# A change to a kernel

A Trainium2 kernel in raw Bass for eight cores. Each change is traced through the code before it is run; then its result is given, and at the end why.

## The inputs

From the reference program:

~~~python
D_MODEL = 1024
BATCH = 8
SEQ = 2048
DEPTH = 2
NORM_EPS = 1e-6
FFN_HALF = 0.5
D_FF = 2816
A_HEAD_DIM = 64
A_WIDTH = D_MODEL // 2
A_HEADS = A_WIDTH // A_HEAD_DIM
W_LORA = 64
A_LORA = 64
G_LORA = 128
GN_EPS = 64e-5
A_PROJ = 3 * A_WIDTH + W_LORA + A_LORA + G_LORA
A_SPLITS = (A_WIDTH, 2 * A_WIDTH, 3 * A_WIDTH, 3 * A_WIDTH + W_LORA,
            3 * A_WIDTH + W_LORA + A_LORA)
B_WIDTH = D_MODEL // 2
B_BLOCKS = 8
B_BLOCK_DIM = B_WIDTH // B_BLOCKS
CONV_WIDTH = 4
LRU_C = 8.0
IN_PROJ = A_PROJ + 2 * B_WIDTH
C_HEAD_DIM = 64
C_HEADS = D_MODEL // C_HEAD_DIM
C_WIDTH = C_HEADS * C_HEAD_DIM
Q_BLOCK = 128
def setup_inputs(seed: int = 0) -> dict:
    key = jax.random.key(seed)
    keys = iter(jax.random.split(key, 64))
    f32 = jnp.float32
    def nrm(shape, scale):
        return scale * jax.random.normal(next(keys), shape, f32)
    def gain(n):
        return 1.0 + nrm((n,), 0.05)
    def ffn_params(prefix, d):
        d[prefix + "_pre_g"] = gain(D_MODEL)
        d[prefix + "_post_g"] = gain(D_MODEL)
        d[prefix + "_w_in"] = nrm((D_MODEL, 2 * D_FF), D_MODEL ** -0.5)
        d[prefix + "_w_out"] = nrm((D_FF, D_MODEL), D_FF ** -0.5)
    d = {"x": nrm((BATCH, SEQ, D_MODEL), 1.0)}
    ffn_params("l0_ffn1", d)
    d["l0_mix_pre_g"] = gain(D_MODEL)
    d["l0_mix_post_g"] = gain(D_MODEL)
    d["l0_w_in"] = nrm((D_MODEL, IN_PROJ), D_MODEL ** -0.5)
    d["l0_mu"] = jax.random.uniform(next(keys), (A_PROJ,), f32, 0.0, 1.0)
    d["l0_w0"] = jnp.linspace(-6.0, -1.0, A_WIDTH, dtype=f32) + nrm((A_WIDTH,), 0.1)
    d["l0_w2"] = nrm((W_LORA, A_WIDTH), 0.1)
    d["l0_a0"] = nrm((A_WIDTH,), 0.1)
    d["l0_a2"] = nrm((A_LORA, A_WIDTH), A_LORA ** -0.5)
    d["l0_g2"] = nrm((G_LORA, A_WIDTH), G_LORA ** -0.5)
    d["l0_k_k"] = 0.85 + nrm((A_WIDTH,), 0.02)
    d["l0_k_a"] = 1.0 + nrm((A_WIDTH,), 0.02)
    d["l0_r_k"] = nrm((A_HEADS, A_HEAD_DIM), 0.1)
    d["l0_lnx_g"] = gain(A_WIDTH)
    d["l0_lnx_b"] = nrm((A_WIDTH,), 0.02)
    d["l0_conv_w"] = nrm((CONV_WIDTH, B_WIDTH), CONV_WIDTH ** -0.5)
    d["l0_conv_b"] = nrm((B_WIDTH,), 0.02)
    d["l0_gate_a_w"] = nrm((B_BLOCKS, B_BLOCK_DIM, B_BLOCK_DIM), B_BLOCK_DIM ** -0.5)
    d["l0_gate_a_b"] = nrm((B_WIDTH,), 0.02)
    d["l0_gate_x_w"] = nrm((B_BLOCKS, B_BLOCK_DIM, B_BLOCK_DIM), B_BLOCK_DIM ** -0.5)
    d["l0_gate_x_b"] = nrm((B_WIDTH,), 0.02)
    a_pow = jax.random.uniform(next(keys), (B_WIDTH,), f32, 0.9, 0.999) ** (1.0 / LRU_C)
    d["l0_lambda"] = jnp.log(a_pow) - jnp.log1p(-a_pow)
    d["l0_w_out"] = nrm((A_WIDTH + B_WIDTH, D_MODEL), (A_WIDTH + B_WIDTH) ** -0.5)
    ffn_params("l0_ffn2", d)
    ffn_params("l1_ffn1", d)
    d["l1_mix_pre_g"] = gain(D_MODEL)
    d["l1_mix_post_g"] = gain(D_MODEL)
    d["l1_w_qkv"] = nrm((D_MODEL, 3 * C_WIDTH), D_MODEL ** -0.5)
    d["l1_w_out"] = nrm((C_WIDTH, D_MODEL), C_WIDTH ** -0.5)
    ffn_params("l1_ffn2", d)
    return d
~~~

## The kernel

This version passes the check below. Parts that the changes do not touch are left out, as marked.

~~~python
import math
from contextlib import ExitStack
import numpy as np
import concourse.bass as bass
import concourse.mybir as mybir
from concourse.bass_utils import run_bass_kernel_spmd
F32 = mybir.dt.float32
BF16 = mybir.dt.bfloat16
AF = mybir.ActivationFunctionType
ALU = mybir.AluOpType
AX = mybir.AxisListType
SEQ = 2048
DM = 1024
DFF = 2816
NJ = 22
NORM_EPS = 1e-6
GN_EPS = 64e-5
NEG_EXP_HALF = -0.6065306597126334
N_CORES = 8
HS = (slice(0, 64), slice(64, 128))
class Sig:
    def __init__(self, name, sem, known):
        self.name, self.sem, self.known = name, sem, known
        self.n, self.at = 0, {}
    def inc(self, key, by=1):
        self.n += by
        self.at[key] = self.n
        return self.sem, by
    def __call__(self, key):
        return self.sem, (1 if self.known is None else self.known[key])
class Sigs:
    def __init__(self, nc, es, known):
        self.nc, self.es, self.known, self.all = nc, es, known, {}
    def __call__(self, name):
        if name not in self.all:
            sem = self.es.enter_context(self.nc.semaphore("s_" + name))
            self.all[name] = Sig(name, sem, None if self.known is None else self.known[name])
        return self.all[name]
class Eng:
    def __init__(self, e):
        self.e, self.past = e, {}
    def wait_ge(self, sem, value):
        if self.past.get(sem.name, 0) < value:
            self.past[sem.name] = value
            self.e.wait_ge(sem, value)
class Background:
    def __init__(self, out):
        self.out, self.q = out, []
    def add(self, chain, period=2):
        self.q.append([chain, period, period])
    def step(self, item):
        for st in item[0]:
            if st is None:
                return
            self.out.append(st)
        self.q.remove(item)
    def tick(self):
        for item in list(self.q):
            item[2] -= 1
            if item[2] <= 0:
                item[2] = item[1]
                self.step(item)
    def drain(self):
        while self.q:
            for item in list(self.q):
                self.step(item)
def ffn_order(k, ffns):
    out = []
    bg = Background(out)
    jobs = [2 * f + b for f in ffns for b in range(2)]
    def pre(ji):
        for sb in range(2):
            n = k.norm("ht", (ji, sb))
            yield ("sq", n, "x", (ji, sb))
            yield None
            yield ("stat", n)
            yield None
            yield ("std", n)
            yield None
            yield ("ht", n, ji, sb, 0)
            yield None
            yield ("ht", n, ji, sb, 1)
    def post(ji):
        for sb in range(2):
            n = k.norm("post", (("f", ji, sb), 7))
            yield ("sq", n, "y", (ji, sb))
            yield None
            yield ("stat", n)
            yield None
            yield ("std", n)
            yield None
            for d2 in range(4):
                if d2 > 0:
                    yield None
                yield ("post", n, ji, sb, d2)
# ... lines 96 to 114 left out
    return out
def up_index(ji, g, jj, sb):
    return ((ji * 2 + g) * 11 + jj) * 2 + sb
def down_index(ji, g, dc, sb):
    return ((ji * 2 + g) * 8 + dc) * 2 + sb
def act_square(k, n, src):
    if n >= 2:
        k.act.wait_ge(*k.s("stat")(n - 2))
    k.nc.scalar.activation(out=k.SQ[n % 2][:, :, :], in_=src, func=AF.Square).then_inc(*k.s("sq").inc(n))
def pe_stat(k, n):
    k.pe.wait_ge(*k.s("sq")(n))
    if n >= 2:
        k.pe.wait_ge(*k.s("std")(n - 2))
    for kc in range(8):
        mm = k.nc.tensor.matmul(k.PS[6 + n % 2][:, :], lhsT=k.ones_m[:, :], rhs=k.SQ[n % 2][:, kc, :],
                                start=(kc == 0), stop=(kc == 7))
    mm.then_inc(*k.s("stat").inc(n))
def act_std(k, n):
    k.act.wait_ge(*k.s("stat")(n))
    if n >= 2:
        k.act.wait_ge(*k.s(k.RSTD_USE[n - 2][0])(k.RSTD_USE[n - 2][1]))
    k.nc.scalar.activation(out=k.RSTD[n % 2][:, :], in_=k.PS[6 + n % 2][:, :], func=AF.Ln,
                           bias=k.eps[:, 0:1]).then_inc(*k.s("std").inc(n))
    k.act.wait_ge(*k.s("std")(n))
    k.nc.scalar.activation(out=k.RSTD[n % 2][:, :], in_=k.RSTD[n % 2][:, :], func=AF.Exp,
                           scale=-0.5).then_inc(*k.s("rstd").inc(n))
def pool_ffn(k, order):
    for st in order:
# ... lines 143 to 158 left out
def pe_ffn(k, order):
    pe, mm = k.pe, k.nc.tensor.matmul
    for st in order:
        if st[0] == "stat":
            pe_stat(k, st[1])
        elif st[0] == "up":
# ... lines 165 to 175 left out
            if i >= 2:
                pe.wait_ge(*k.s("gated")(i - 2))
            for kc in range(8):
                m = mm(k.PS[2 + i % 2][:, :], lhsT=win[:, kc, 128:256], rhs=ht[:, kc, cols],
                       start=(kc == 0), stop=(kc == 7))
            m.then_inc(*k.s("upm").inc(i))
        elif st[0] == "down":
# ... lines 183 to 186 left out
            pe.wait_ge(*k.s(f"wout{(q // 2) % 3}")(q // 2))
            pe.wait_ge(*k.s("gated")(up_index(ji, g, 10, sb)))
            if q >= 2 and ((q - 2) // 16) % 2 == 0:
                pe.wait_ge(*k.s("ycopy")(q - 2))
# ... lines 191 to 196 left out
def act_ffn(k, order):
    act, nc = k.act, k.nc
    for st in order:
# ... lines 200 to 213 left out
        elif st[0] == "up":
            i = up_index(*st[1:])
            act.wait_ge(*k.s("gate")(i))
            if i >= 2:
                act.wait_ge(*k.s("gated")(i - 2))
            nc.scalar.activation(out=k.SG[i % 2][:, :], in_=k.PS[i % 2][:, :],
                                 func=AF.Silu).then_inc(*k.s("silu").inc(i))
# ... lines 221 to 228 left out
def dve_ffn(k, order):
    dve, nc = k.dve, k.nc
    for st in order:
# ... lines 232 to 245 left out
        elif st[0] == "up":
# ... lines 247 to 253 left out
            nc.vector.tensor_tensor(out=k.ACTT[:, jj, sb * 512:(sb + 1) * 512], in0=k.SG[i % 2][:, :],
                                    in1=k.PS[2 + i % 2][:, :], op=ALU.mult).then_inc(*k.s("gated").inc(i))
        elif st[0] == "down" and st[2] == 1:
            _, ji, g, dc, sb = st
# ... lines 258 to 271 left out
def dve_post(k, n, yt, cols, tok, gi, d2, key, done, done_key):
    for dc in (2 * d2, 2 * d2 + 1):
        v = k.nc.vector.scalar_tensor_tensor(
            out=yt[:, dc, cols], in0=yt[:, dc, cols], scalar=k.gains[:, gi, dc:dc + 1],
            in1=k.RSTD[n % 2][:, :], op0=ALU.mult, op1=ALU.mult)
        v.then_inc(*k.s("post").inc((key, dc)))
    for dc in (2 * d2, 2 * d2 + 1):
        k.dve.wait_ge(*k.s("post")((key, dc)))
        v = k.nc.vector.tensor_tensor(out=k.XT[:, dc, tok:tok + 512], in0=k.XT[:, dc, tok:tok + 512],
                                      in1=yt[:, dc, cols], op=ALU.add)
    v.then_inc(*done.inc(done_key))
LRU_STEPS = ((("xb0", 0), -0.10), (("xb0", 1), -0.10), (("xb0", 2), -0.10), (("xb0", 3), -0.10),
# ... lines 284 to 303 left out
    for st, tb, c in out:
        if st in ("px", "pg", "lo"):
# ... lines 306 to 312 left out
def sp_spill(k):
    for tb in range(4):
        cols = slice(tb * 512, (tb + 1) * 512)
        for d2 in range(4):
            k.sp.wait_ge(*k.s("xadd")((tb // 2, tb % 2, d2)))
            for kc in (2 * d2, 2 * d2 + 1):
                k.nc.sync.dma_start(out=k.spill[:, kc, cols], in_=k.XT[:, kc, cols]
                                    ).then_inc(*k.s(f"spill{tb}").inc("all", 16))
def sp_lru(k):
    nc = k.nc
    nc.sync.dma_start(out=k.PL, in_=k.D["l0_pl"][:, :].rearrange("p (c n) -> p c n", c=4)).then_inc(*k.s("pl").inc(0, 16))
    nc.sync.dma_start(out=k.PH[:, :, :], in_=k.D["l0_ph"][:, :].rearrange("p (h n) -> p h n", h=4)
                      ).then_inc(*k.s("ph").inc(0, 16))
    nc.sync.dma_start(out=k.MUL[:, :], in_=k.D["l0_mul"][:, :]).then_inc(*k.s("mul").inc(0, 16))
    nc.sync.dma_start(out=k.LNG[:, :, :], in_=k.D["l0_lnx"][:, :].rearrange("p (n c) -> p n c", n=2)
                      ).then_inc(*k.s("lnx").inc(0, 16))
    nc.sync.wait_ge(*k.s("lnx")(0))
def pool_lru(k, order):
# ... lines 331 to 339 left out
    nc.gpsimd.dma_start(out=k.WA2[64:128, :], in_=k.D["l0_a2"][:, :]).then_inc(*k.s("a2").inc(0, 16))
    nc.gpsimd.dma_start(out=k.G2[:, :], in_=k.D["l0_g2"][:, :]).then_inc(*k.s("g2").inc(0, 16))
    for hs in HS:
        for dst, pat, cmp_, cm in ((k.M512, [[0, 8], [1, 64]], ALU.is_gt, 0), (k.MUS, [[0, 8], [1, 64]], ALU.is_gt, -1),
# ... lines 344 to 350 left out
    for hp in range(3):
        nc.gpsimd.dma_start(out=k.WH[hp], in_=k.D["l0_w_hp"][hp].rearrange("p (kc n) -> p kc n", kc=8)
                            ).then_inc(*k.s(f"wh{hp}").inc(0, 16))
    for st, tb, c in order:
# ... lines 355 to 371 left out
def pe_lru(k, order):
    pe, mm = k.pe, k.nc.tensor.matmul
    def to_bank(key):
        b, emptied = k.LFILL[key]
        if emptied is not None:
            pe.wait_ge(*k.s(emptied[0])(emptied[1]))
        return k.PS[b]
    for st, tb, c in order:
# ... lines 380 to 382 left out
        elif st in ("px", "pg"):
# ... lines 384 to 398 left out
        elif st == "xcb":
# ... lines 400 to 402 left out
            bank = to_bank(("ga", tb, c))
            mm(bank[:, :], lhsT=k.GAW[:, c, :], rhs=k.XCb[c], start=True, stop=True).then_inc(*k.s(f"lp{c}").inc((tb, "ga")))
            bank = to_bank(("gx", tb, c))
            mm(bank[:, :], lhsT=k.GXW[:, c, :], rhs=k.XCb[c], start=True, stop=True).then_inc(*k.s(f"lp{c}").inc((tb, "gx")))
def act_lru(k, order):
    act, f, oa, ov = k.act, k.nc.scalar.activation, k.s("oa"), k.s("ov")
    for st, tb, c in order:
        lp, la, lv, lg = (k.s(f"{x}{c % 4}") for x in ("lp", "la", "lv", "lg"))
        t = k.L[c % 4]
        bank = lambda name: k.PS[k.LFILL[(name, tb, c)][0]][:, :]
# ... lines 413 to 474 left out
    for st, tb, c in order:
# ... lines 476 to 544 left out
def dve_const(k):
# ... lines 546 to 554 left out
    v.memset(k.BLK[0:64, 0:64], 1.0)
    v.memset(k.BLK[64:128, 64:128], 1.0).then_inc(*ov.inc("blk"))
    dve.wait_ge(*ov("blk"))
    v.tensor_scalar(out=k.BLKM[:, :], in0=k.BLK[:, :], scalar1=1.0 / 64, scalar2=None, op0=ALU.mult)
    for hp in range(4):
# ... lines 560 to 562 left out
    for hp in range(4):
# ... lines 564 to 572 left out
    bg = Background(out)
    def chain(tb):
        n = k.norm("post", (("o", m, tb), 7))
        yield ("sq", n, tb)
        yield None
        yield ("stat", n)
        yield None
        yield ("std", n)
        yield None
        for d2 in range(4):
            if d2 > 0:
                yield None
            yield ("post", n, tb, d2)
    for tb in range(4):
        for dc in range(8):
# ... lines 588 to 593 left out
def pe_outproj(k, m, order):
    pe, mm = k.pe, k.nc.tensor.matmul
    for st in order:
        if st[0] == "stat":
            pe_stat(k, st[1])
        elif st[0] == "proj":
# ... lines 600 to 604 left out
            for kc in range(8):
                v = mm(k.PS[4 + i % 2][:, :], lhsT=k.WO[:, kc, dc * 128:(dc + 1) * 128],
                       rhs=k.OT[:, kc, tb * 512:(tb + 1) * 512], start=(kc == 0), stop=(kc == 7))
            v.then_inc(*k.s("oproj").inc(i))
def act_outproj(k, m, order):
    act = k.act
    for st in order:
# ... lines 612 to 617 left out
        elif st[0] == "proj":
            _, tb, dc = st
            i = (m * 4 + tb) * 8 + dc
            act.wait_ge(*k.s("oproj")(i))
            if tb >= 2:
                act.wait_ge(*k.s("oadd")((m, tb - 2, dc // 2)))
            k.nc.scalar.activation(out=k.YTO[tb % 2][:, dc, :], in_=k.PS[4 + i % 2][:, :],
                                   func=AF.Copy).then_inc(*k.s("oy").inc(i))
def dve_outproj(k, m, order):
    for st in order:
        if st[0] == "post":
            _, n, tb, d2 = st
            k.dve.wait_ge(*k.s("rstd")(n))
            if m == 0:
                k.dve.wait_ge(*k.s(f"xback{tb}")("all"))
            dve_post(k, n, k.YTO[tb % 2], slice(0, 512), tb * 512, k.GMIX[m] + 1, d2, ("o", m, tb),
                     k.s("oadd"), (m, tb, d2))
AUNITS = [(g, hp, kt) for g in range(4) for hp in range(8) for kt in range(4 * g + 3, -1, -1)]
AFIRST = {(g, hp): AUNITS.index((g, hp, 4 * g + 3)) for g in range(4) for hp in range(8)}
ALAST = {(g, hp): AUNITS.index((g, hp, 0)) for g in range(4) for hp in range(8)}
NW = 5
def mixer1_order(k):
    out = []
    bg = Background(out)
    k.ASQ_ON = {}
    def norm(what, g, use, on):
        k.AN_USE.append(use)
        n = len(k.AN_USE) - 1
        k.ASQ_ON[n] = on
        return n, [("asq", n, what, g, on), None, ("astat", n), None, ("arstd", n, g), None]
    def pre(g):
        n, steps = norm("x", g, ("aht", g), "act" if g == 0 else "pool")
        yield from steps
        for half in range(2):
            yield ("aht", n, g, half)
            yield None
        for blk in range(4):
            for tp in range(2):
                yield ("pv", g, blk, tp)
                yield None
        for hp in range(8):
            yield ("pk", g, hp)
            yield None
            yield ("pq", g, hp)
            yield None
    def post(g):
        on = "act" if g == 3 else "pool"
        for dc in range(8):
            yield ("oproj", g, dc)
            yield None
        n, steps = norm("y", g, ("apost", (g, 7)), on)
        yield from steps
        for d2 in range(4):
            yield ("apost", n, g, d2)
            yield None
    def ffn(g):
        on = "act" if g == 3 else "pool"
        n, steps = norm("x2", g, ("fht", g), on)
        yield from steps
        for half in range(2):
            yield ("fht", n, g, half)
            yield None
        for half in range(2):
            late = None
            for jj in range(11):
                for kind in ("fg", "fu"):
                    if late is not None:
                        yield (late[0] + "e",) + late[1:]
                    late = (kind, g, half, jj)
                    yield late
                    yield None
            yield (late[0] + "e",) + late[1:]
            for dc in range(8):
                yield ("fd", g, half, dc)
                yield None
        n, steps = norm("y2", g, ("fpost", (g, 7)), on)
        yield from steps
        for d2 in range(4):
            yield ("fpost", n, g, d2)
            yield None
    def window(g):
        if g > 0:
            yield from post(g - 1)
            yield from ffn(g - 1)
        if g < 3:
            yield from pre(g + 1)
    bg.add(pre(0))
    bg.drain()
    out.extend([("kv", 0, 0), ("kv", 0, 1), ("qk", 0)])
    for i in range(len(AUNITS) + 2):
        if i + 1 < len(AUNITS):
# ... lines 709 to 711 left out
            out.append(("qk", i + 1))
        if i < len(AUNITS):
            out.append(("e", i))
        if i >= 2:
            out.append(("av", i - 2))
            g, hp, kt = AUNITS[i - 2]
            if kt == 0:
                out.append(("otev", g, hp))
                if hp == 7 and g < 3:
                    bg.add(window(g + 1), 1)
                if (g, hp) != (3, 6) and (g, hp) != (3, 7):
                    g2, hp2 = (g, hp + 2) if hp < 6 else (g + 1, hp - 6)
                    if hp2 < 2 and ("pq", g2, 7) not in out:
                        bg.drain()
                    out.append(("kv", g2, hp2))
        if i == 0:
            bg.add(window(0), 1)
        bg.tick()
        if i < len(AUNITS):
            out.extend([("ln", i), ("tri", i), ("acc", i)])
            g = AUNITS[i][0]
            if g == 1 or (g == 2 and i % 2 == 0):
                bg.tick()
        if 1 <= i <= len(AUNITS):
            out.append(("att", i - 1))
    bg.drain()
    bg.add(post(3))
    bg.drain()
    bg.add(ffn(3))
    bg.drain()
    k.WAT, done = {}, []
    for st in out:
        key = weight_of(st)
        if key is not None:
            if key not in k.WAT:
                k.WAT[key] = len(k.WAT)
                done.append(None)
            done[k.WAT[key]] = st
    with_loads, of = [("ld", i, key, None) for key, i in k.WAT.items() if i < NW], list(k.WAT)
    for st in out:
        with_loads.append(st)
        key = weight_of(st)
# ... lines 754 to 756 left out
    k.ABANK, emptied = {}, {}
    free, n = [7], 0
    for st in with_loads:
# ... lines 760 to 762 left out
        if st[0] in ("pv", "pk", "pq", "oproj", "astat", "fg", "fu", "fd"):
# ... lines 764 to 771 left out
def weight_of(st):
    return {"pv": lambda: ("wv", st[1], st[2]), "pk": lambda: ("wqk", st[1], st[2]), "pq": lambda: ("wqk", st[1], st[2]),
            "oproj": lambda: ("wo", st[1], st[2]), "fg": lambda: ("win", st[1], st[2] * 11 + st[3]),
            "fu": lambda: ("win", st[1], st[2] * 11 + st[3]),
            "fd": lambda: ("wout", st[1], st[2], st[3])}.get(st[0], lambda: None)()
def aunit(i):
    g, hp, kt = AUNITS[i]
    d = kt - 4 * g
    return g, hp, kt, d, max(d, 0) * 128
def sp_mixer1(k, order):
    sp, nc = k.sp, k.nc
    for st in order:
        if st[0] == "pk":
            _, g, hp = st
            i = g * 8 + hp
            sp.wait_ge(*k.s("pkev")((g, hp)))
            nc.sync.dma_start(out=k.kdram[hp, :, g * 512:(g + 1) * 512], in_=k.KST[i % 2][:, :]
                              ).then_inc(*k.s(f"kst{i % 2}").inc(i, 16))
        elif st[0] == "pv":
            _, g, blk, tp = st
            i = (g * 4 + blk) * 2 + tp
            sp.wait_ge(*k.s("pvev")((g, blk, tp)))
            for tt in range(2):
                nc.sync.dma_start(out=k.vdram[2 * blk:2 * blk + 2, :, 4 * g + 2 * tp + tt, :].rearrange("h p c -> p h c"),
                                  in_=k.VST[i % 2][:, tt, :].rearrange("p (h c) -> p h c", h=2)
                                  ).then_inc(*k.s(f"vst{i % 2}").inc(i, 16))
        elif st[0] == "kv":
            _, g, hp = st
            slot, j = hp % 2, g * 8 + hp
            if j >= 2:
                sp.wait_ge(*k.s("av")(ALAST[((j - 2) // 8, (j - 2) % 8)]))
            sp.wait_ge(*k.s(f"kst{j % 2}")(j))
            for tp in range(2):
                i = (g * 4 + hp // 2) * 2 + tp
                sp.wait_ge(*k.s(f"vst{i % 2}")(i))
            nc.sync.dma_start(out=k.KB[slot][:, 0:(g + 1) * 512], in_=k.kdram[hp, :, 0:(g + 1) * 512]
                              ).then_inc(*k.s(f"kld{slot}").inc(j, 16))
            nc.sync.dma_start(out=k.VB[slot][:, 0:4 * g + 4, :], in_=k.vdram[hp, :, 0:4 * g + 4, :]
                              ).then_inc(*k.s(f"vld{slot}").inc(j, 16))
        elif st[0] == "fpost":
            _, _, g, d2 = st
            cols = slice(g * 512, (g + 1) * 512)
            sp.wait_ge(*k.s("fadd")((g, d2)))
            for kc in (2 * d2, 2 * d2 + 1):
                nc.sync.dma_start(out=k.outT[kc * 128:(kc + 1) * 128, cols], in_=k.XT[:, kc, cols]
                                  ).then_inc(*k.s("out").inc("all", 16))
    sp.wait_ge(*k.s("out")("all"))
def pool_mixer1(k, order):
# ... lines 820 to 823 left out
    for st in order:
# ... lines 825 to 839 left out
        elif st[0] == "asq" and st[4] == "pool":
            _, n, what, g, _ = st
            pool.wait_ge(*k.s("astat")(n - 1))
            asq_wait(k, pool, what, g)
            src = k.XT[:, :, g * 512:(g + 1) * 512] if what[0] == "x" else k.YT1[:, :, :]
            for kc in range(8):
                v = nc.gpsimd.tensor_tensor(out=k.ASQ[:, kc, :], in0=src[:, kc, :], in1=src[:, kc, :], op=ALU.mult)
            v.then_inc(*k.s("asq_pool").inc(n))
def asq_wait(k, eng, what, g):
    if what == "x2":
        eng.wait_ge(*k.s("aadd")((g, 3)))
    elif what == "y":
        eng.wait_ge(*k.s("aoprojev")((g, 7)))
    elif what == "y2":
        eng.wait_ge(*k.s("fdev")((g, 1, 7)))
def pe_mixer1(k, order):
    pe, mm = k.pe, k.nc.tensor.matmul
    for st in order:
        kind = st[0]
        if st in k.ABANK:
# ... lines 860 to 867 left out
        if kind == "astat":
            n = st[1]
            pe.wait_ge(*k.s("asq_" + k.ASQ_ON[n])(n))
            for kc in range(8):
                m = mm(bank, lhsT=k.ones_m[:, :], rhs=k.ASQ[:, kc, :], start=(kc == 0), stop=(kc == 7))
            m.then_inc(*k.s("astat").inc(n))
        elif kind == "pv":
            _, g, blk, tp = st
            pe.wait_ge(*k.s("aht")(g))
            for tt in range(2):
                tok = (2 * tp + tt) * 128
                for kc in range(8):
                    m = mm(bank[:, tt * 256:(tt + 1) * 256], lhsT=k.HTQ[:, kc, tok:tok + 128], rhs=w[:, kc, :],
                           start=(kc == 0), stop=(kc == 7))
            m.then_inc(*k.s("pv").inc(st[1:]))
        elif kind in ("pk", "pq"):
            c0 = 0 if kind == "pq" else 128
# ... lines 885 to 894 left out
        elif kind in ("fg", "fu"):
# ... lines 896 to 900 left out
        elif kind == "fd":
            _, g, half, dc = st
            wo = k.W[n % NW][:, 0:1408].rearrange("p (kc c) -> p kc c", kc=11)
            pe.wait_ge(*k.s("factt")((g, half, 10)))
            for jj in range(11):
                m = mm(bank, lhsT=wo[:, jj, :], rhs=k.ACTQ[:, jj, :], start=(jj == 0), stop=(jj == 10))
            m.then_inc(*k.s("fd").inc(st[1:]))
        elif kind == "qk":
            i = st[1]
# ... lines 910 to 954 left out
def act_mixer1(k, order):
    act, f = k.act, k.nc.scalar.activation
    for st in order:
        kind = st[0]
        if kind == "asq" and st[4] == "act":
            _, n, what, g, _ = st
            if n > 0:
                act.wait_ge(*k.s("astat")(n - 1))
            asq_wait(k, act, what, g)
            f(out=k.ASQ[:, :, :], in_=k.XT[:, :, g * 512:(g + 1) * 512] if what[0] == "x" else k.YT1[:, :, :],
              func=AF.Square).then_inc(*k.s("asq_act").inc(n))
        elif kind == "arstd":
            n = st[1]
            act.wait_ge(*k.s("astat")(n))
            if n >= 1:
                act.wait_ge(*k.s(k.AN_USE[n - 1][0])(k.AN_USE[n - 1][1]))
            f(out=k.ARSTD[:, :], in_=k.P8[:, k.ABANK[("astat", n)][0], :], func=AF.Ln,
              bias=k.eps[:, 0:1]).then_inc(*k.s("arms").inc(n))
            act.wait_ge(*k.s("arms")(n))
            f(out=k.ARSTD[:, :], in_=k.ARSTD[:, :], func=AF.Exp, scale=-0.5).then_inc(*k.s("arstd").inc(n))
        elif kind == "fge" and st[1] < 3:
            key, fe = st[1:], k.FE[:, :]
            act.wait_ge(*k.s("fgc")(key))
            if fprev(key) is not None:
                act.wait_ge(*k.s("factt")(fprev(key)))
            f(out=fe, in_=k.FG[:, :], func=AF.Exp, scale=-1.0).then_inc(*k.s("fe").inc((key, "e")))
            act.wait_ge(*k.s("fe")((key, "e")))
            f(out=fe, in_=fe, func=AF.Ln, bias=1.0).then_inc(*k.s("fe").inc((key, "l")))
            act.wait_ge(*k.s("fe")((key, "l")))
            f(out=fe, in_=fe, func=AF.Exp, scale=-1.0).then_inc(*k.s("fe").inc(key))
        elif kind == "fge":
            key, m = st[1:], (st[2] * 11 + st[3]) % 2
            act.wait_ge(*k.s("fg")(key))
            if fprev(key) is not None and fprev(fprev(key)) is not None:
                act.wait_ge(*k.s("factt")(fprev(fprev(key))))
            f(out=k.E[m][:, 0, :], in_=k.P8[:, k.ABANK[("fg",) + key][0], :], func=AF.Silu).then_inc(*k.s("fe").inc(key))
        elif kind == "e":
            i = st[1]
# ... lines 993 to 1016 left out
def fprev(key):
    i = (key[0] * 2 + key[1]) * 11 + key[2] - 1
    return None if i < 0 else (i // 22, i // 11 % 2, i % 11)
def sums_later(i):
    g, hp, kt, d, c0 = aunit(i)
    return d != 3 and kt != 0
def dve_mixer1(k, order):
    dve, v = k.dve, k.nc.vector
    v.memset(k.nones[:, :], -1.0)
    v.memset(k.zeros[:, :], 0.0).then_inc(*k.s("zb").inc(0))
    for st in order:
        kind = st[0]
        if st in k.ABANK:
            bank = k.P8[:, k.ABANK[st][0], :]
        if kind == "aht":
            _, n, g, half = st
            dve.wait_ge(*k.s("arstd")(n))
            if g == 1:
                dve.wait_ge(*k.s("pq")((0, 7)))
            elif g > 1:
                dve.wait_ge(*k.s("fu")((g - 2, 1, 10)))
            for kc in range(4 * half, 4 * half + 4):
                m = v.scalar_tensor_tensor(out=k.HTQ[:, kc, :], in0=k.XT[:, kc, g * 512:(g + 1) * 512],
                                           scalar=k.gains[:, k.GMIX[1], kc:kc + 1], in1=k.ARSTD[:, :],
                                           op0=ALU.mult, op1=ALU.mult)
            if half == 1:
                m.then_inc(*k.s("aht").inc(g))
        elif kind == "pv":
            _, g, blk, tp = st
            i = (g * 4 + blk) * 2 + tp
            dve.wait_ge(*k.s("pv")(st[1:]))
            if i >= 2:
                dve.wait_ge(*k.s(f"vst{i % 2}")(i - 2))
            v.tensor_copy(out=k.VST[i % 2][:, :, :], in_=bank.rearrange("p (a b) -> p a b", a=2)
                          ).then_inc(*k.s("pvev").inc(st[1:]))
        elif kind == "pk":
            _, g, hp = st
            i = g * 8 + hp
            dve.wait_ge(*k.s("pk")(st[1:]))
            if i >= 2:
                dve.wait_ge(*k.s(f"kst{i % 2}")(i - 2))
            v.tensor_copy(out=k.KST[i % 2][:, :], in_=bank).then_inc(*k.s("pkev").inc(st[1:]))
        elif kind == "pq":
            _, g, hp = st
            dve.wait_ge(*k.s("pq")(st[1:]))
            if g >= 2:
                dve.wait_ge(*k.s("qk")(ALAST[(g - 2, hp)]))
            v.tensor_scalar(out=k.QT[g % 2][:, hp, :], in0=bank, scalar1=0.125, scalar2=None,
                            op0=ALU.mult).then_inc(*k.s("pqev").inc(st[1:]))
        elif kind == "otev":
            _, g, hp = st
            dve.wait_ge(*k.s("av")(ALAST[(g, hp)]))
            if g >= 1:
                dve.wait_ge(*k.s("aoproj")((g - 1, 7)))
            v.tensor_copy(out=k.OTQ[:, hp, :], in_=k.P8[:, 6, :]).then_inc(*k.s("otev").inc((g, hp)))
        elif kind == "oproj":
            _, g, dc = st
            dve.wait_ge(*k.s("aoproj")(st[1:]))
            if g > 0:
                dve.wait_ge(*k.s("fadd")((g - 1, dc // 2)))
            v.tensor_copy(out=k.YT1[:, dc, :], in_=bank).then_inc(*k.s("aoprojev").inc(st[1:]))
        elif kind == "apost":
            _, n, g, d2 = st
            xt = k.XT[:, :, g * 512:(g + 1) * 512]
            dve.wait_ge(*k.s("arstd")(n))
            for dc in (2 * d2, 2 * d2 + 1):
                v.scalar_tensor_tensor(out=k.YT1[:, dc, :], in0=k.YT1[:, dc, :], scalar=k.gains[:, k.GMIX[1] + 1, dc:dc + 1],
# ... lines 1084 to 1089 left out
        elif kind == "fht":
            _, n, g, half = st
            dve.wait_ge(*k.s("arstd")(n))
            dve.wait_ge(*(k.s("pq")((g + 1, 7)) if g < 3 else k.s("fu")((2, 1, 10))))
            for kc in range(4 * half, 4 * half + 4):
                m = v.scalar_tensor_tensor(out=k.HTQ[:, kc, :], in0=k.XT[:, kc, g * 512:(g + 1) * 512],
                                           scalar=k.gains[:, k.GPRE[3], kc:kc + 1], in1=k.ARSTD[:, :],
                                           op0=ALU.mult, op1=ALU.mult)
            if half == 1:
                m.then_inc(*k.s("fht").inc(g))
        elif kind == "fge" and st[1] < 3:
            key = st[1:]
            dve.wait_ge(*k.s("fg")(key))
            if fprev(key) is not None:
                dve.wait_ge(*k.s("factt")(fprev(key)))
            v.tensor_scalar(out=k.FG[:, :], in0=k.P8[:, k.ABANK[("fg",) + key][0], :], scalar1=-40.0, scalar2=None,
                            op0=ALU.max).then_inc(*k.s("fgc").inc(key))
        elif kind == "fue":
            key, half, jj = st[1:], st[2], st[3]
            up = k.P8[:, k.ABANK[("fu",) + key][0], :]
            if st[1] < 3:
                dve.wait_ge(*k.s("fu")(key))
                dve.wait_ge(*k.s("fe")((key, "e")))
                v.tensor_tensor(out=k.FG[:, :], in0=k.FG[:, :], in1=up, op=ALU.mult).then_inc(*k.s("fm").inc(key))
                gated, other = k.FG[:, :], k.FE[:, :]
                dve.wait_ge(*k.s("fm")(key))
            else:
                gated, other = k.E[(half * 11 + jj) % 2][:, 0, :], up
                dve.wait_ge(*k.s("fu")(key))
            dve.wait_ge(*k.s("fe")(key))
            if (st[1], half) != (0, 0):
                dve.wait_ge(*k.s("fd")((st[1], 0, 7) if half == 1 else (st[1] - 1, 1, 7)))
            v.tensor_tensor(out=k.ACTQ[:, jj, :], in0=gated, in1=other, op=ALU.mult).then_inc(*k.s("factt").inc(key))
        elif kind == "fd":
            _, g, half, dc = st
            dve.wait_ge(*k.s("fd")(st[1:]))
            if half == 0:
                dve.wait_ge(*k.s("aadd")((g, dc // 2)))
                v.tensor_copy(out=k.YT1[:, dc, :], in_=bank).then_inc(*k.s("fdev").inc(st[1:]))
            else:
# ... lines 1130 to 1132 left out
        elif kind == "fpost":
            _, n, g, d2 = st
            xt = k.XT[:, :, g * 512:(g + 1) * 512]
            dve.wait_ge(*k.s("arstd")(n))
            for dc in (2 * d2, 2 * d2 + 1):
                v.scalar_tensor_tensor(out=k.YT1[:, dc, :], in0=k.YT1[:, dc, :], scalar=k.gains[:, k.GPOST[3], dc:dc + 1],
# ... lines 1139 to 1171 left out
    k.FG = t("FG", [128, 512])
    k.FE = t("FE", [128, 512])
    k.E = [t("E", [128, 2, 512]) for _ in range(2)]
# ... lines 1175 to 1184 left out
PROJ = ("r", "k", "v")
FRONT = ("sa", "pr", "pk", "pv", "kk", "cum", "nrm", "kh", "kn", "til")
MIDDLE = ("tV", "tB", "mN", "mQ", "tK", "s1", "tA", "x1", "s2", "mL", "x2", "s3", "mB", "x3", "s4", "mK", "x4", "s5",
          "r0", "x5")
BACK = ("u0", "m1", "gt", "rm", "c0", "c1", "c2", "c3", "c4", "c5", "c6", "c7", "y", "mean", "bn", "var", "t1", "out")
MASKED = {"mN": ("N", "Bt", "At", "MUS"), "mQ": ("Q", "At", "Bt", "MLS"), "mL": ("LAK", "Kt", "At", "MUS"),
          "mB": ("ARB", "Bt", "Rt", "MUI"), "mK": ("ARK", "Kt", "Rt", "MUI")}
MOVED = {"tV": ("V64", "VT"), "tB": ("B64", "Bt"), "tK": ("K64", "Kt"), "tA": ("A64", "At")}
NU = 16
LAGS = ((0.0, FRONT), (1.2, MIDDLE), (2.35, BACK))
RINGS = {"f": (0, 2), "m": (2, 3), "b": (5, 2)}
H_BANK = 7
CH = [slice(c * 64, (c + 1) * 64) for c in range(8)]
# ... lines 1198 to 1205 left out
    for st, u in out:
# ... lines 1207 to 1216 left out
    if st in ("pr", "pk", "pv"):
# ... lines 1218 to 1220 left out
    if st in MOVED:
        return [("m", MOVED[st][0], ("ra", (u, MOVED[st][0])))]
    if st in MASKED:
# ... lines 1224 to 1236 left out
def sp_rwkv(k):
    k.sp.wait_ge(*k.s("rv")((NU - 1, "Bt")))
    k.sp.wait_ge(*k.s("rg")((NU - 1, "RK")))
    sp_reload(k, (0, 1, 4, 5))
def sp_reload(k, rows):
    for tb in range(4):
        cols = slice(tb * 512, (tb + 1) * 512)
        for kc in rows:
            k.nc.sync.dma_start(out=k.XT[:, kc, cols], in_=k.spill[:, kc, cols]
                                ).then_inc(*k.s(f"xback{tb}").inc("all", 16))
def pool_rwkv(k, order):
# ... lines 1248 to 1250 left out
    F = k.F
    for st, u in order:
        hp, q = u % 4, u // 4
        X = k.X[u % 3]
# ... lines 1255 to 1304 left out
def pe_rwkv(k, order):
    pe, mm = k.pe, k.nc.tensor.matmul
    ra, rv, rg, rp = k.s("ra"), k.s("rv"), k.s("rg"), k.s("rp")
    def to_bank(u, name):
        b, emptied = k.FILL[(u, name)]
        if emptied is not None:
            pe.wait_ge(*k.s(emptied[0])(emptied[1]))
        return k.PS[b]
    def products(out, lhs, rhs):
        for c in range(8):
            for hs in HS:
                m = mm(out[hs, CH[c]], lhsT=lhs[hs, CH[c]], rhs=rhs[hs, CH[c]], start=True, stop=True)
        return m
    def gather(out, lhs, rhs, first):
        for c in range(8):
            for hs in HS:
                m = mm(out[hs, CH[c]], lhsT=lhs[hs, CH[c]], rhs=rhs[hs, CH[c]], start=first and c == 0, stop=True,
                       skip_group_check=True)
        return m
    for st, u in order:
        hp, q = u % 4, u // 4
        tok = slice(q * 512, (q + 1) * 512)
        X, M = k.X[u % 3], k.M[u % 2]
        N = k.N
        if st == "sa":
            pe.wait_ge(*k.s("w2")(0))
            pe.wait_ge(*k.s("a2")(0))
            for p in range(4):
                cols = slice(p * 128, (p + 1) * 128)
                bank = to_bank(u, f"SIG{p}")
                mm(bank[:, :], lhsT=k.WA2[0:64, cols], rhs=k.TWAL[0:64, tok], start=True,
                   stop=True).then_inc(*rp.inc((u + p, "SIG")))
                bank = to_bank(u, f"A{p}")
                mm(bank[:, :], lhsT=k.WA2[64:128, cols], rhs=k.TWAL[64:128, tok], start=True,
                   stop=True).then_inc(*rp.inc((u + p, "A")))
        elif st in ("pr", "pk", "pv"):
            which = PROJ.index(st[1])
# ... lines 1342 to 1347 left out
        elif st == "nrm":
            pe.wait_ge(*ra((u, "KK2")))
            bank = to_bank(u, "NRM")
            mm(bank[:, :], lhsT=k.BLK[:, :], rhs=k.KK2, start=True, stop=True).then_inc(*rp.inc((u, "NRM")))
        elif st in MOVED:
            dst, src = MOVED[st]
# ... lines 1354 to 1359 left out
        elif st in MASKED:
# ... lines 1361 to 1366 left out
        elif st[0] == "s":
            l = int(st[1])
            P, Q = (N["N"], N["Q"]) if l % 2 == 1 else (N["N2"], N["Q2"])
# ... lines 1370 to 1430 left out
        elif st == "mean":
            pe.wait_ge(*ra((u, "Yb")))
            bank = to_bank(u, "MEAN")
            mm(bank[:, :], lhsT=k.BLKM[:, :], rhs=k.Z["Yb"], start=True, stop=True).then_inc(*rp.inc((u, "MEAN")))
        elif st == "bn":
            pe.wait_ge(*rg((u, "RK")))
            bank = to_bank(u, "BN")
            mm(bank[:, :], lhsT=k.BLKR[:, hp, :], rhs=X["RK"], start=True, stop=True).then_inc(*rp.inc((u, "BN")))
        elif st == "var":
            pe.wait_ge(*ra((u, "Sq")))
            bank = to_bank(u, "VAR")
            mm(bank[:, :], lhsT=k.BLKM[:, :], rhs=k.Z["Sq"], start=True, stop=True).then_inc(*rp.inc((u, "VAR")))
        elif st == "out":
            pe.wait_ge(*k.s("g2")(0))
            bank = to_bank(u, "G")
            mm(bank[:, :], lhsT=k.G2[:, hp * 128:(hp + 1) * 128], rhs=k.SGL[:, tok], start=True,
               stop=True).then_inc(*rp.inc((u, "G")))
def act_rwkv(k, order):
    act, f = k.act, k.nc.scalar.activation
    ra, rv, rg, rp = k.s("ra"), k.s("rv"), k.s("rg"), k.s("rp")
    F, N, Z = k.F, k.N, k.Z
    for st, u in order:
        hp, q = u % 4, u // 4
        X, M = k.X[u % 3], k.M[u % 2]
        bank = lambda name: k.PS[k.FILL[(u, name)][0]][:, :]
# ... lines 1456 to 1464 left out
        elif st in ("pr", "pk", "pv"):
# ... lines 1466 to 1491 left out
        elif st in MOVED:
# ... lines 1493 to 1515 left out
        elif st in ("u0", "m1", "gt"):
# ... lines 1517 to 1538 left out
def dve_rwkv(k, order):
    dve, v = k.dve, k.nc.vector
    ra, rv, rg, rp = k.s("ra"), k.s("rv"), k.s("rg"), k.s("rp")
    F, N, Z = k.F, k.N, k.Z
    b3 = lambda ap: ap.rearrange("p (a b) -> p a b", a=8)
    for st, u in order:
        hp, q = u % 4, u // 4
        X, M = k.X[u % 3], k.M[u % 2]
        bank = lambda name: k.PS[k.FILL[(u, name)][0]][:, :]
        if st in ("pr", "pk", "pv"):
# ... lines 1549 to 1583 left out
        elif st in MASKED:
# ... lines 1585 to 1641 left out
GAIN_NAMES = ["l0_ffn1_pre_g", "l0_ffn1_post_g", "l0_mix_pre_g", "l0_mix_post_g", "l0_ffn2_pre_g", "l0_ffn2_post_g",
              "l1_ffn1_pre_g", "l1_ffn1_post_g", "l1_mix_pre_g", "l1_mix_post_g", "l1_ffn2_pre_g", "l1_ffn2_post_g"]
HALF_GAINS = [1, 5, 7, 11]
FFN_NAMES = ("l0_ffn1", "l0_ffn2", "l1_ffn1", "l1_ffn2")
class Kernel:
    GPRE = [0, 4, 6, 10]
    GPOST = [1, 5, 7, 11]
    GMIX = [2, 8]
    def __init__(self, es, known):
        self.nc = nc = bass.Bass("TRN2", target_bir_lowering=False)
        self.es, self.s = es, Sigs(nc, es, known)
        self.pe, self.act, self.dve = Eng(nc.tensor), Eng(nc.scalar), Eng(nc.vector)
        self.pool, self.sp = Eng(nc.gpsimd), Eng(nc.sync)
        self.n_barrier = {}
        self.RSTD_USE, self.AN_USE, self.SHARED_BANK = [], [], {}
        self.n_tiles = 0
    def norm(self, signal, key):
        self.RSTD_USE.append((signal, key))
        return len(self.RSTD_USE) - 1
    def barrier(self, eng):
        n = self.n_barrier.get(eng.e, 0)
        self.n_barrier[eng.e] = n + 1
        eng.e.drain().then_inc(self.bar, 1)
        eng.e.wait_ge(self.bar, 5 * (n + 1))
def dram(k):
    nc = k.nc
    def given(name, shape):
        return nc.dram_tensor(name, list(shape), F32, kind="ExternalInput").ap()
# ... lines 1670 to 1678 left out
    k.spill = nc.dram_tensor("xt_spill", [128, 8, SEQ], F32, kind="Internal").ap()
# ... lines 1680 to 1683 left out
    k.kdram = nc.dram_tensor("k_all", [8, 128, SEQ], BF16, kind="Internal").ap()
    k.vdram = nc.dram_tensor("v_all", [8, 128, 16, 128], BF16, kind="Internal").ap()
    k.outT = nc.dram_tensor("outT", [DM, SEQ], F32, kind="ExternalOutput").ap()
def home(k):
    nc = k.nc
    def place(es):
        def tile(name, shape, dt=F32):
            k.n_tiles += 1
            return es.enter_context(nc.sbuf_tensor(f"{name}_{k.n_tiles}", shape, dt))
        return tile
    t = place(k.es)
    k.bar = k.es.enter_context(nc.semaphore("bar"))
# ... lines 1696 to 1707 left out
    k.P8 = k.es.enter_context(nc.psum_tensor("ps", [128, 8, 512], F32))
# ... lines 1709 to 1725 left out
    def __init__(self, flat):
        self.flat, self.n = flat, 0
    def f32(self, n):
        self.n += n
        return self.flat[:, self.n - n:self.n]
    def b16(self, n):
        return self.f32(n // 2).bitcast(BF16)
    def norm(self):
        return [self.b16(4096).rearrange("p (a b) -> p a b", a=8) for _ in range(2)], [self.f32(512) for _ in range(2)]
# ... lines 1735 to 1794 left out
def norm_at(k, which):
    k.SQ, k.RSTD = k.norm_home[which]
# ... lines 1797 to 1915 left out
def build_program():
    _, known = build(None)
    nc, again = build(known)
    assert again == known
    return nc
def _col(v):
    return np.ascontiguousarray(np.asarray(v, np.float32).reshape(8, 128).T)
# ... lines 1923 to 1966 left out
_CACHE = {}
# ... lines 1968 to 1982 left out
~~~

## The check

Each version is built for the chip and then run in the instruction-level simulator with its race detector on. The run must end, and the outputs must be finite and agree with the reference within bounds. A version can fail by a data race, a semaphore race, a deadlock, NaN or inf, wrong values, a read of memory that it has not written, or a refusal by the build. The simulator fills memory that was never written with NaN and refuses most reads of bytes that still belong to an earlier tile.

## Change 1, to the kernel above

~~~diff
--- before.py
+++ after.py
@@ -644,8 +644,15 @@
         k.AN_USE.append(use)
         n = len(k.AN_USE) - 1
         k.ASQ_ON[n] = on
-        return n, [("asq", n, what, g, on), None, ("astat", n), None, ("arstd", n, g), None]
+        return n, [("asq", n, what, g, on)] + [None] * (6 if on == "pool" else 1) + [("astat", n), None, ("arstd", n, g), None]
+    def fill(st, tight):
+        yield st
+        yield None
+        yield (st[0] + "e",) + st[1:]
+        if not tight:
+            yield None
     def pre(g):
+        tight = g < 2
         n, steps = norm("x", g, ("aht", g), "act" if g == 0 else "pool")
         yield from steps
         for half in range(2):
@@ -653,43 +660,40 @@
             yield None
         for blk in range(4):
             for tp in range(2):
-                yield ("pv", g, blk, tp)
-                yield None
+                yield from fill(("pv", g, blk, tp), tight)
         for hp in range(8):
-            yield ("pk", g, hp)
-            yield None
-            yield ("pq", g, hp)
-            yield None
+            yield from fill(("pk", g, hp), tight)
+            yield from fill(("pq", g, hp), tight)
     def post(g):
         on = "act" if g == 3 else "pool"
         for dc in range(8):
-            yield ("oproj", g, dc)
-            yield None
+            yield from fill(("oproj", g, dc), True)
         n, steps = norm("y", g, ("apost", (g, 7)), on)
         yield from steps
         for d2 in range(4):
             yield ("apost", n, g, d2)
             yield None
     def ffn(g):
-        on = "act" if g == 3 else "pool"
+        on, tight = "act" if g == 3 else "pool", g in (0, 3)
         n, steps = norm("x2", g, ("fht", g), on)
         yield from steps
         for half in range(2):
             yield ("fht", n, g, half)
             yield None
         for half in range(2):
-            late = None
             for jj in range(11):
-                for kind in ("fg", "fu"):
-                    if late is not None:
-                        yield (late[0] + "e",) + late[1:]
-                    late = (kind, g, half, jj)
-                    yield late
+                yield ("fg", g, half, jj)
+                yield None
+                if jj > 0:
+                    yield ("gated", g, half, jj - 1)
+                yield ("fge", g, half, jj)
+                if not tight:
                     yield None
-            yield (late[0] + "e",) + late[1:]
+                yield ("sig", g, half, jj)
+                yield from fill(("fu", g, half, jj), tight)
+            yield ("gated", g, half, 10)
             for dc in range(8):
-                yield ("fd", g, half, dc)
-                yield None
+                yield from fill(("fd", g, half, dc), tight)
         n, steps = norm("y2", g, ("fpost", (g, 7)), on)
         yield from steps
         for d2 in range(4):
@@ -721,7 +725,7 @@
                     bg.add(window(g + 1), 1)
                 if (g, hp) != (3, 6) and (g, hp) != (3, 7):
                     g2, hp2 = (g, hp + 2) if hp < 6 else (g + 1, hp - 6)
-                    if hp2 < 2 and ("pq", g2, 7) not in out:
+                    if hp2 < 2 and ("pqe", g2, 7) not in out:
                         bg.drain()
                     out.append(("kv", g2, hp2))
         if i == 0:
@@ -729,9 +733,7 @@
         bg.tick()
         if i < len(AUNITS):
             out.extend([("ln", i), ("tri", i), ("acc", i)])
-            g = AUNITS[i][0]
-            if g == 1 or (g == 2 and i % 2 == 0):
-                bg.tick()
+            bg.tick()
         if 1 <= i <= len(AUNITS):
             out.append(("att", i - 1))
     bg.drain()
@@ -781,13 +783,13 @@
 def sp_mixer1(k, order):
     sp, nc = k.sp, k.nc
     for st in order:
-        if st[0] == "pk":
+        if st[0] == "pke":
             _, g, hp = st
             i = g * 8 + hp
             sp.wait_ge(*k.s("pkev")((g, hp)))
             nc.sync.dma_start(out=k.kdram[hp, :, g * 512:(g + 1) * 512], in_=k.KST[i % 2][:, :]
                               ).then_inc(*k.s(f"kst{i % 2}").inc(i, 16))
-        elif st[0] == "pv":
+        elif st[0] == "pve":
             _, g, blk, tp = st
             i = (g * 4 + blk) * 2 + tp
             sp.wait_ge(*k.s("pvev")((g, blk, tp)))
@@ -972,7 +974,7 @@
               bias=k.eps[:, 0:1]).then_inc(*k.s("arms").inc(n))
             act.wait_ge(*k.s("arms")(n))
             f(out=k.ARSTD[:, :], in_=k.ARSTD[:, :], func=AF.Exp, scale=-0.5).then_inc(*k.s("arstd").inc(n))
-        elif kind == "fge" and st[1] < 3:
+        elif kind == "sig" and st[1] < 3:
             key, fe = st[1:], k.FE[:, :]
             act.wait_ge(*k.s("fgc")(key))
             if fprev(key) is not None:
@@ -982,7 +984,7 @@
             f(out=fe, in_=fe, func=AF.Ln, bias=1.0).then_inc(*k.s("fe").inc((key, "l")))
             act.wait_ge(*k.s("fe")((key, "l")))
             f(out=fe, in_=fe, func=AF.Exp, scale=-1.0).then_inc(*k.s("fe").inc(key))
-        elif kind == "fge":
+        elif kind == "fge" and st[1] == 3:
             key, m = st[1:], (st[2] * 11 + st[3]) % 2
             act.wait_ge(*k.s("fg")(key))
             if fprev(key) is not None and fprev(fprev(key)) is not None:
@@ -1026,8 +1028,8 @@
     v.memset(k.zeros[:, :], 0.0).then_inc(*k.s("zb").inc(0))
     for st in order:
         kind = st[0]
-        if st in k.ABANK:
-            bank = k.P8[:, k.ABANK[st][0], :]
+        if (kind[:-1],) + st[1:] in k.ABANK:
+            bank = k.P8[:, k.ABANK[(kind[:-1],) + st[1:]][0], :]
         if kind == "aht":
             _, n, g, half = st
             dve.wait_ge(*k.s("arstd")(n))
@@ -1041,7 +1043,7 @@
                                            op0=ALU.mult, op1=ALU.mult)
             if half == 1:
                 m.then_inc(*k.s("aht").inc(g))
-        elif kind == "pv":
+        elif kind == "pve":
             _, g, blk, tp = st
             i = (g * 4 + blk) * 2 + tp
             dve.wait_ge(*k.s("pv")(st[1:]))
@@ -1049,14 +1051,14 @@
                 dve.wait_ge(*k.s(f"vst{i % 2}")(i - 2))
             v.tensor_copy(out=k.VST[i % 2][:, :, :], in_=bank.rearrange("p (a b) -> p a b", a=2)
                           ).then_inc(*k.s("pvev").inc(st[1:]))
-        elif kind == "pk":
+        elif kind == "pke":
             _, g, hp = st
             i = g * 8 + hp
             dve.wait_ge(*k.s("pk")(st[1:]))
             if i >= 2:
                 dve.wait_ge(*k.s(f"kst{i % 2}")(i - 2))
             v.tensor_copy(out=k.KST[i % 2][:, :], in_=bank).then_inc(*k.s("pkev").inc(st[1:]))
-        elif kind == "pq":
+        elif kind == "pqe":
             _, g, hp = st
             dve.wait_ge(*k.s("pq")(st[1:]))
             if g >= 2:
@@ -1069,7 +1071,7 @@
             if g >= 1:
                 dve.wait_ge(*k.s("aoproj")((g - 1, 7)))
             v.tensor_copy(out=k.OTQ[:, hp, :], in_=k.P8[:, 6, :]).then_inc(*k.s("otev").inc((g, hp)))
-        elif kind == "oproj":
+        elif kind == "oproje":
             _, g, dc = st
             dve.wait_ge(*k.s("aoproj")(st[1:]))
             if g > 0:
@@ -1102,25 +1104,26 @@
             dve.wait_ge(*k.s("fg")(key))
             if fprev(key) is not None:
                 dve.wait_ge(*k.s("factt")(fprev(key)))
-            v.tensor_scalar(out=k.FG[:, :], in0=k.P8[:, k.ABANK[("fg",) + key][0], :], scalar1=-40.0, scalar2=None,
+            v.tensor_scalar(out=k.FG[:, :], in0=bank, scalar1=-40.0, scalar2=None,
                             op0=ALU.max).then_inc(*k.s("fgc").inc(key))
-        elif kind == "fue":
+        elif kind == "fue" and st[1] < 3:
+            key = st[1:]
+            dve.wait_ge(*k.s("fu")(key))
+            dve.wait_ge(*k.s("fe")((key, "e")))
+            v.tensor_tensor(out=k.FG[:, :], in0=k.FG[:, :], in1=bank, op=ALU.mult).then_inc(*k.s("fm").inc(key))
+        elif kind == "gated":
             key, half, jj = st[1:], st[2], st[3]
-            up = k.P8[:, k.ABANK[("fu",) + key][0], :]
+            dve.wait_ge(*k.s("fe")(key))
             if st[1] < 3:
+                dve.wait_ge(*k.s("fm")(key))
+                gated, other = k.FG[:, :], k.FE[:, :]
+            else:
                 dve.wait_ge(*k.s("fu")(key))
-                dve.wait_ge(*k.s("fe")((key, "e")))
-                v.tensor_tensor(out=k.FG[:, :], in0=k.FG[:, :], in1=up, op=ALU.mult).then_inc(*k.s("fm").inc(key))
-                gated, other = k.FG[:, :], k.FE[:, :]
-                dve.wait_ge(*k.s("fm")(key))
-            else:
-                gated, other = k.E[(half * 11 + jj) % 2][:, 0, :], up
-                dve.wait_ge(*k.s("fu")(key))
-            dve.wait_ge(*k.s("fe")(key))
+                gated, other = k.E[(half * 11 + jj) % 2][:, 0, :], k.P8[:, k.ABANK[("fu",) + key][0], :]
             if (st[1], half) != (0, 0):
                 dve.wait_ge(*k.s("fd")((st[1], 0, 7) if half == 1 else (st[1] - 1, 1, 7)))
             v.tensor_tensor(out=k.ACTQ[:, jj, :], in0=gated, in1=other, op=ALU.mult).then_inc(*k.s("factt").inc(key))
-        elif kind == "fd":
+        elif kind == "fde":
             _, g, half, dc = st
             dve.wait_ge(*k.s("fd")(st[1:]))
             if half == 0:
~~~

### Trace

1. Hunks in order.
 - `norm`: six `None` instead of one between `asq` and `astat` when on Pool. ASQ, `asq_pool`, `astat`.
 - `fill`, `pre`, `post`: each projection is a fill plus an "e" step. ABANK banks, VST, KST, QT, YT1.
 - `ffn`: order becomes `fg`, `gated(jj-1)`, `fge`, `sig`, `fu`, `fue`. FG, FE, E, ACTQ.
 - Drain test on `pqe`; second `bg.tick()` for every unit.
 - `sp_mixer1`: stores keyed on `pke`, `pve`. KST, VST, `kst*`, `vst*`.
 - `act_mixer1`: sigmoid under `sig` for g<3, Silu under `fge` for g==3.
 - `dve_mixer1`: bank lookup strips a letter; `pve`, `pke`, `pqe`, `oproje`, `fde`; `fue` split into `fue` and `gated`.
 No tile, shape or semaphore name is new.

2. Norm distance. Does the delay let ASQ or ARSTD be overwritten early? The Pool step waits `astat(n - 1)`, PE waits `"asq_" + k.ASQ_ON[n]`, and ACT waits `AN_USE[n - 1]`. The `None`s only move `astat` later in a chain that emits nothing else meanwhile. Closed by those waits.

3. Names. `weight_of` uses `.get(st[0], lambda: None)()`, so `pve`, `fde`, `sig`, `gated` load no weight. PE and bank assignment still see `pv`, `pk`, `pq`, `oproj`, `fg`, `fu`, `fd`. On DVE, `("pve",0,1,0)` looks up `("pv",0,1,0)`; `("fde",g,1,7)` looks up `("fd",g,1,7)`; `("e",i)` looks up `("",i)`, which matches no fill kind shown. Every DVE branch using `bank` in the printed text was renamed to an "e" kind. The left-out second half of the `fd` branch uses whatever that lookup sets, which is the right bank under this key.

4. Projection chain, group 0: `pv(0,0,0)`, `pve`, `pv(0,0,1)`, `pve`, and so on. i=0 and i=1 use VST[0] and VST[1]; i=2 waits `vst0(0)`, whose DMAs SP issues at `pve` i=0 after `pvev`. Last of the group: `pk` hp=7 goes to KST[1], waiting `kst1(5)`. SP's `kv` waits `kst{j%2}(j)` and both `vst`. Is a `kv` ever placed before its stores? `bg.drain()` runs unless `("pqe", g2, 7)` is in `out`, and `pqe` for hp=7 is the last real step of `pre`. For non-tight g a trailing `None` may leave an empty chain in `q`; it emits nothing more. Closed.

5. Window timing. `window(g)` enters at the second unit of group g's first head. For g=1 a head has 8 units, so about 16 ticks pass before `otev(1,0)`, which waits `aoproj((0,7))`. `oproj` takes one tick per dc when tight: tick 1 emits `oproj` 0, tick 2 emits `oproje` 0 and `oproj` 1, tick 8 emits `oproj` 7. So `oproj(0,7)` precedes `otev(1,0)`. For g=2 and g=3 heads have 12 and 16 units, and ticks are two per unit throughout, so the margin grows. `qk` for the next group comes during or after hp=7, behind the drain at hp=6's last `av`. Closed.

6. FFN, g<3, jj=0. PE `fg(0)`; DVE `fge` clamps into FG and increments `fgc`; ACT `sig` waits `fgc`, writes FE and gives `(key,"e")`, `(key,"l")`, `key`; PE `fu(0)`; DVE `fue` waits `fu` and `(key,"e")`, multiplies FG in place and increments `fm`. Then `fg(1)`, a tick gap, and `gated(0)` waits `fe(key)` and `fm(key)` and writes ACTQ, incrementing `factt`. Does `fue` overwrite FG while ACT reads it? ACT's read is the first Exp, and `(key,"e")` is its completion. The same wait also carries `fgc`, since that Exp waited for it.

7. Middle trip, jj=5. The list is `fg(5)`, `gated(4)`, `fge(5)`, `sig(5)`, `fu(5)`, `fue(5)`, `fg(6)`, `gated(5)`. `fge(5)` writes FG only after `factt(4)`, and `sig(5)` writes FE only after `factt(4)`; `gated(4)` precedes both. Last trip: `yield ("gated", g, half, 10)` follows `fue(10)`, so all eleven are covered once per half, and `fd` waits `factt((g, half, 10))`. ACTQ reuse waits `fd((g,0,7))` or `fd((g-1,1,7))`. No race.

8. RAW within DVE for `gated`. The Trainium skill's VectorE page warns that DRAIN does not make a same-engine read-after-write safe. `dve.wait_ge(*k.s("fm")(key))` is kept in `gated`, before the read of FG. Closed.

9. FFN g=3. ACT `fge` reads the `fg` bank and writes E[m], after `factt` two keys back; `gated(jj-2)` precedes it. `fue` has no DVE branch here. `gated` waits `fe` and `fu`, then reads E and the `fu` bank by explicit key, not the stale `bank`. `fg(jj+1)` now stands before `gated(jj)`. If their bank is the same, PE stalls on `factt(jj)`; DVE needs only `fu(jj)` and `fe(jj)`, both issued before, and no attention step lies between because `ffn(3)` is drained alone. No cycle.

10. The same displacement for g<3 is more delicate: attention steps can sit between `fg(jj+1)` and `gated(jj)`. What releases the `fu` bank? The assignment lines are left out. Printed DVE code makes the last read of that bank in `fue`, which increments `fm`; if `fm` is the release, `fue(jj)` is earlier than `fg(jj+1)` and nothing blocks. Were it `factt`, PE would hold later `qk` steps while DVE sat behind attention work, a possible cycle. The unseen line cannot be settled here, and the printed lines do not show the fault. For `fg`, either `fgc` or `fe` comes before `fu(jj)` in the list.

11. PSUM and legality. The new operands are an already used PSUM bank and SBUF tiles; `fue` and the g=3 `gated` each take one PSUM input, within the PSUM page's limit of one for VectorE. No Pool instruction touches PSUM. A fill waits for the previous release, so a bank collision needs a wrong release, which the printed code does not show.

12. HTQ and YT1 reuse. `fht` waits `pq((g+1,7))` and `aht` waits `fu((g-2,1,10))`, both PE signals issued earlier in the chain. `oproje` waits `fadd((g-1, dc//2))`; `asq` on "y" waits `aoprojev((g,7))`, and "y2" waits `fdev((g,1,7))`, both emitted by "e" steps before `asq`. These stay ordered.

13. Weighing. No certain fault was found. The riskiest new access is `gated` reading FG and FE after `fg(jj+1)` was queued; it is closed by the waits on `fe(key)` and `fm(key)` and by `factt(fprev(key))` before the next writes. The remaining doubt is a deadlock through the unseen bank release. The forecast is that the version passes.

Verdict before the run: it passes the check (chance of passing: 83 in 100).

### Result

The version passed the check.

## Why change 1 passed

A near version deadlocked:

~~~text
DeadlockException: Deadlock detected!
simulate(): machine quiescent with 5 timeline(s) still parked — deadlock:
  Core 0: DVE waits for an instruction of its own.
  Core 0: DVE is stuck at I-4001 (EventSemaphore, just before kernel.py:1103): s_factt (Sem176) is 0 and must be >= 1. DVE I-4005 (TensorTensor, kernel.py:1121) would add 1, but comes 4 instructions after this wait, on the same engine; 87 more instructions would add to it.
[cut]
~~~

From that version to this one:

~~~diff
--- before.py
+++ after.py
@@ -683,7 +683,11 @@
         for half in range(2):
             for jj in range(11):
-                yield from fill(("fg", g, half, jj), tight)
+                yield ("fg", g, half, jj)
+                yield None
                 if jj > 0:
                     yield ("gated", g, half, jj - 1)
+                yield ("fge", g, half, jj)
+                if not tight:
+                    yield None
                 yield ("sig", g, half, jj)
                 yield from fill(("fu", g, half, jj), tight)
~~~

The change splits the old `fue` step, so the product into `ACTQ`, which increments `factt`, becomes a DVE step of its own, `gated`. For all but the last `jj` of a half, it now runs after the next `fg` fill has been queued. The place most easily broken is its position relative to `fge`. For every key of groups 0 to 2 with a predecessor, the DVE step `fge` waits on `factt(fprev(key))` before it overwrites `FG`, and only `gated` of that earlier key, on the same DVE queue, supplies the count.

The passing order yields `("gated", g, half, jj - 1)` before `("fge", g, half, jj)`. The deciding rule is therefore in the code: an increment must precede, in its own engine's order, the wait that needs it. The Trainium skill's PSUM page calls the VectorE queue strict FIFO.

In the near version `fill(("fg", g, half, jj), tight)` yields `fge` itself, ahead of `gated`. Its message shows exactly that: DVE stuck at I-4001 with `s_factt` at 0, needing 1, while I-4005 on the same engine would add 1 four instructions later. One plus the 87 others is 88, that is 4 × 2 × 11 `gated` products. The parked key is likely the second of group 0, `jj` 1, where `factt` is still 0.

`gated` keeps its waits on `fe(key)` and `fm(key)`.

The trace in hindsight. The forecast was right. Step 7 decided it: `factt(4)` guards `fge(5)`, and "`gated(4)` precedes both"; the near version breaks that order.

Step 12 is too general in "`fht` waits `pq((g+1,7))` and `aht` waits `fu((g-2,1,10))`": `fht` for g=3 waits `fu((2,1,10))`, and `aht` for g=1 waits `pq((0,7))` and for g=0 neither; `oproje` waits `fadd` only for g above 0. Its finding survives. Step 5 is too general in "`window(g)` enters at the second unit of group g's first head": `window(0)` is added at `i == 0`, the first unit. Its count for g=1 stands.

Steps 9 to 11 touch bank release, whose lines are left out. Step 10's possible cycle was a guess about which signal releases the `fu` bank; the pass shows that no such deadlock occurs in the simulated run. A chip run is not run.

To carry over. When a software pipeline moves a producing step past the next iteration's fill, check on each in-order engine that the producer's increment is still issued before that engine's own wait for it.
